# A change to a kernel

A Trainium2 kernel in Tile. Each change is traced through the code before it is run; then its result is given, and at the end why.

## The inputs

From the reference program:

~~~python
D_MODEL = 1024
BATCH = 1
SEQ = 256
DEPTH = 2
N_GROUPS = 4
GROUP_WIDTH = D_MODEL // N_GROUPS
MIX_WIDTH = N_GROUPS * GROUP_WIDTH
HEAD_DIM = 64
GROUP_HEADS = GROUP_WIDTH // HEAD_DIM
N_IN_SLICES = 10
ROPE_THETA = 10000.0
MOBA_BLOCK = 256
MOBA_TOPK = 3
MOBA_QCHUNK = 16
DILATED_CONFIGS = ((128, 1), (512, 4), (2048, 16))
GMLP_CHUNK = 128
GMLP_GROUPS = 4
CONV_WIDTH = 31
D_FF_DENSE = 2816
N_EXPERTS = 8
TOP_K = 2
D_FF_EXPERT = 3584
MOE_ROW_BLOCK = 256
N_DENSE_LAYERS = (DEPTH + 1) // 2
N_MOE_LAYERS = DEPTH // 2
NORM_EPS = 1e-6
NEG_INF = -1e30
ATTN_SCALE = HEAD_DIM ** -0.5
kernel_name = 'hybrid_moba_dilated_gmlp_conformer_moe_block'
~~~

The reference program's inputs, by name, type and shape:

~~~text
x: float32 [1, 256, 1024]
c: float32 [1, 1024]
positions: int32 [1, 256]
ada_w: float32 [2, 1024, 6144]
ada_b: float32 [2, 6144]
mix_pre_g: float32 [2, 1024]
mix_post_g: float32 [2, 1024]
ffn_pre_g: float32 [2, 1024]
ffn_post_g: float32 [2, 1024]
w_in: float32 [2, 1024, 2560]
w_out: float32 [2, 1024, 1024]
group_out_g: float32 [2, 4, 256]
gmlp_ws: float32 [2, 4, 128, 128]
gmlp_b: float32 [2, 4, 128]
conv_w: float32 [2, 31, 256]
conv_b: float32 [2, 256]
conv_ln_g: float32 [2, 256]
conv_ln_b: float32 [2, 256]
ffn_w_gate: float32 [1, 1024, 2816]
ffn_w_up: float32 [1, 1024, 2816]
ffn_w_down: float32 [1, 2816, 1024]
router_w: float32 [1, 1024, 8]
router_b: float32 [1, 8]
moe_w_gate: float32 [1, 8, 1024, 3584]
moe_w_up: float32 [1, 8, 1024, 3584]
moe_w_down: float32 [1, 8, 3584, 1024]
~~~

## The kernel

This version passes the check below. Parts that the changes do not touch are left out, as marked.

~~~python
import math
from contextlib import ExitStack, contextmanager
from functools import partial
import numpy as _np
import concourse.bass as bass
import concourse.tile as tile
from concourse import mybir
from concourse._compat import with_exitstack
F = mybir.dt.float32
FR = mybir.dt.float32r
I32 = mybir.dt.int32
AF = mybir.ActivationFunctionType
OP = mybir.AluOpType
P = 128
D = 1024
S = 256
KC = D // P
NL = 2
EPS = 1e-6
HD = 64
NE = 8
FF = 2816
FE = 3584
CW = 31
# ... lines 25 to 45 stand in the diff
               ("mix_post", NL * KC), ("ffn_post", NL * KC), ("group_g", NL * KC),
               ("conv_w", NL * 2 * CW), ("conv_b", NL * 2), ("gmlp_b", NL * 4), ("router", KC * NE),
               ("freq", 32)):
    VEC[_n] = (_o, _w)
    _o += _w
NV = _o
CON, CON2 = {}, {}
for _c, _l in ((CON, (("ident", P), ("ones", P), ("upper", P), ("iota", P), ("lower", NE * NE))),
# ... lines 54 to 59 left out
NCON, NCON2 = CON.pop(None), CON2.pop(None)
# ... lines 61 to 69 left out
def kernel_body(ctx: ExitStack, tc: tile.TileContext, a: dict):
    nc = tc.nc
    V, A, G, T, SY = nc.vector, nc.scalar, nc.gpsimd, nc.tensor, nc.sync
    const = ctx.enter_context(tc.tile_pool(name="const", bufs=1))
    rawp = ctx.enter_context(tc.tile_pool(name="rawp", bufs=RAW))
    hip = ctx.enter_context(tc.tile_pool(name="hip", bufs=HL))
    lop = ctx.enter_context(tc.tile_pool(name="lop", bufs=HL))
    small = ctx.enter_context(tc.tile_pool(name="small", bufs=3))
    mmp = ctx.enter_context(tc.tile_pool(name="mmp", bufs=4, space=bass.MemoryType.PSUM))
    trp = ctx.enter_context(tc.tile_pool(name="trp", bufs=2, space=bass.MemoryType.PSUM))
    accp = ctx.enter_context(tc.tile_pool(name="accp", bufs=2, space=bass.MemoryType.PSUM))
    gatep = ctx.enter_context(tc.tile_pool(name="gatep", bufs=1))
    sqp = ctx.enter_context(tc.tile_pool(name="sqp", bufs=1))
    hTp = ctx.enter_context(tc.tile_pool(name="hTp", bufs=1))
    early = ExitStack()
    pre = early.enter_context(tc.tile_pool(name="pre", bufs=1))
    rawp1 = early.enter_context(tc.tile_pool(name="rawp1", bufs=RAW1))
    con = const.tile([P, NCON], F, name="con")
# ... lines 88 to 90 left out
    rbias = const.tile([P, NE], F, name="rbias")
    posi = const.tile([P, 2], I32, name="posi")
    x = const.tile([P, 2, D], F, name="x")
    gw = pre.tile([P, NL, 4, P], F, name="gw")
    half_ = const.tile([P, 4], F, name="half")
# ... lines 96 to 99 left out
    def vc(n, i, w=KC):
        o = VEC[n][0] + i
        return vec[:, o:o + w]
    ident, ones = cn("ident"), cn("ones")
    def mm_t(name):
        return mmp.tile([P, 512], F, name=name, tag="mm")
    def tr_t(name):
        return trp.tile([P, 4, P], F, name=name, tag="tr")
    def acc_t(name):
        return accp.tile([P, 512], F, name=name, tag="acc")
    ring = {"n": 0, "pool": rawp1, "bufs": RAW1, "ready": []}
    def load(src):
        if ring["ready"]:
            return ring["ready"].pop(0)
        i = ring["n"] % (RAW + (ring["bufs"] if ring["pool"] else 0))
        ring["n"] += 1
        t = (rawp if i < RAW else ring["pool"]).tile([P, UN], F, name="raw", tag="raw")
        SY.dma_start(t, src)
        return t
    def part(raw, i, later=None):
        hi = hip.tile([P, HU], F, name="hi", tag="hi")
        lo = lop.tile([P, HU], F, name="lo", tag="lo")
        A.copy(fr(hi), raw[:, i * HU:(i + 1) * HU])
        def low():
            V.tensor_sub(fr(lo), raw[:, i * HU:(i + 1) * HU], hi)
        low() if later is None else later.append(low)
        return hi, lo
    def split(src):
        raw = load(src)
        return [part(raw, i) for i in range(2)]
    region = ExitStack()
    def order(engines):
        region.close()
        region.enter_context(tc.manual_schedule(engines=engines))
    done = []
    @contextmanager
    def behind():
        with ExitStack() as s:
            for ins in done:
                s.enter_context(tc.issue_after(ins.ins))
            yield
    units = []
    ahead = {"half": 0, "raw": None, "parts": {}, "taken": 0}
    def half(later=None):
        u, i = divmod(ahead["half"], 2)
        if u < len(units):
            if i == 0:
                ahead["raw"] = load(units[u])
            ahead["parts"].setdefault(u, []).append(part(ahead["raw"], i, later))
            ahead["half"] += 1
    def take():
        u = ahead["taken"]
        ahead["taken"] += 1
        return ahead["parts"].pop(u)
    def mms(todo):
        for ps, xh, xl, w, off, n, first, last in todo:
            hi, o = w[off // HU][0], off % HU
            T.matmul(ps, fr(xh), fr(hi[:, o:o + n]), start=first, stop=False)
            T.matmul(ps, fr(xl), fr(hi[:, o:o + n]), start=False, stop=False)
        for ps, xh, xl, w, off, n, first, last in todo:
            lo, o = w[off // HU][1], off % HU
            T.matmul(ps, fr(xh), fr(lo[:, o:o + n]), start=False, stop=last)
# ... lines 162 to 169 left out
    def meansq(dst, src, n, of):
        junk = sqp.tile([P, n], F, name="junk", tag="junk")
        return A.activation(junk, src, AF.Square, scale=of ** -0.5, accum_out=dst)
    sil = pre.tile([P, KC], F, name="sil")
    sil32 = pre.tile([P, KC, 32], F, name="sil32")
    sc = pre.tile([P, 2, 2, 32], F, name="sc")
    mod = const.tile([P, NL, 6, KC], F, name="mod")
    def silu_c():
        V.tensor_scalar(sil, vc("c", 0), 0.5, None, op0=OP.mult)
        th = small.tile([P, KC], F, name="cth", bufs=1)
        A.activation(th, sil, AF.Tanh)
        V.scalar_tensor_tensor(sil, th, 1.0, sil, op0=OP.add, op1=OP.mult)
        V.tensor_copy(sil32, sil[:, :, None].to_broadcast([P, KC, 32]))
    def angles():
        with tc.tile_pool(name="ang", bufs=1) as angp:
# ... lines 185 to 187 left out
            for b in range(2):
                V.tensor_scalar(ang[:, b, :], vc("freq", 0, 32), posf[:, b:b + 1], None, op0=OP.mult)
# ... lines 190 to 193 left out
            for i, ph in enumerate((0.25, 0.0)):
# ... lines 195 to 199 left out
                V.scalar_tensor_tensor(r, k, -C1, ang, op0=OP.mult, op1=OP.add)
                V.scalar_tensor_tensor(r, k, -C2, r, op0=OP.mult, op1=OP.add)
                V.scalar_tensor_tensor(r, k, -C3, r, op0=OP.mult, op1=OP.add)
                if i == 0:
# ... lines 204 to 217 stand in the diff
                raw = load(a["ada_w"][l, s, u])
                for j in range(2):
                    k = 2 * u + j
                    junk = spare["pool"].tile([P, D], F, name="ajunk", tag="ajunk", bufs=1)
                    V.tensor_tensor_reduce(junk, raw[:, j * D:(j + 1) * D], spare["sil"], 1.0, 0.0, OP.mult, OP.add,
                                           accum_out=mod[:, l, s, k:k + 1])
# ... lines 224 to 230 stand in the diff
            for j in range(2):
                for n in range(2):
                    o = 32 * (2 * j + n)
                    T.matmul(ps[o:o + 32, :], sil32[:, 2 * u + j, :], raw[:, j * D + n * 512:j * D + (n + 1) * 512],
                             start=u == 0, stop=u == 3, tile_position=(0, o))
            yield
        acc = sqp.tile([P, D], F, name="arow", tag="k4", bufs=2)
        A.copy(acc[:, :512], ps)
        yield
        tp = tr_t("aps2")
        for k in range(4):
            T.transpose(tp[:, k, :], acc[:, k * P:(k + 1) * P], ident)
# ... lines 243 to 249 stand in the diff
            ps = tr_t("gps")
            for k in range(4):
                dg = small.tile([P, P], F, name="diag", tag="diag")
                V.tensor_scalar(dg, ident, cols[:, 4 * n + k:4 * n + k + 1], None, op0=OP.mult)
                T.matmul(ps[:, k, :], ones, dg, start=True, stop=True)
            A.copy(g[:, n * 512:(n + 1) * 512], ps.rearrange("p a b -> p (a b)"))
    def gate_rows(l, s):
        g = gatep.tile([P, D], F, name="gate", tag="gate")
        in_rows(g, mod[:, l, s, :])
        return g
    def prenorm(l, f):
        hT = [hTp.tile([P, KC, S], F, name=f"hT{i}", tag=f"hT{i}") for i in range(2)]
        xn = {}
        def scale(b):
            st = small.tile([P, 4], F, name="pst", tag="pst")
            for n in range(2):
                sq = meansq(st[:, n:n + 1], x[:, b, n * 512:(n + 1) * 512], 512, D)
            rsqrt(st[:, 2:3], st[:, 0:1], 1, st[:, 1:2], EPS)
            xn[b] = sqp.tile([P, D], F, name="xn", tag="k4", bufs=2)
            for g in range(2):
                sl = slice(g * 512, (g + 1) * 512)
                ins = V.tensor_scalar(xn[b][:, sl], x[:, b, sl], st[:, 2:3], None, op0=OP.mult)
            return ins, sq
        def turn(b):
            hf = sqp.tile([P, KC, P], F, name="hfl", tag="k4", bufs=2)
            for g in range(2):
# ... lines 276 to 287 left out
                A.copy(fr(hT[0][sl]), fl)
                V.tensor_sub(fr(hT[1][sl]), fl, hT[0][sl])
        return hT, scale, turn
    def firstnorm(l, f, pool):
        hT, scale, _ = prenorm(l, f)
        xT = pool.tile([P, KC, S], F, name="xT0")
        def before():
            for b in range(2):
                st = small.tile([P, 4], F, name="pst", tag="pst")
                for n in range(2):
                    meansq(st[:, n:n + 1], x[:, b, n * 512:(n + 1) * 512], 512, D)
                rsqrt(st[:, 2:3], st[:, 0:1], 1, st[:, 1:2], EPS)
                xn = sqp.tile([P, D], F, name="xn", tag="k4", bufs=2)
                for g in range(2):
                    sl = slice(g * 512, (g + 1) * 512)
                    V.tensor_scalar(xn[:, sl], x[:, b, sl], st[:, 2:3], None, op0=OP.mult)
                for g in range(2):
# ... lines 305 to 307 left out
                    V.tensor_copy(xT[:, 4 * g:4 * g + 4, b * P:(b + 1) * P], ps)
        def after():
            for g in range(4):
                fl = sqp.tile([P, 2, S], F, name="fl", tag="k4", bufs=2)
# ... lines 312 to 322 left out
    def postnorm(b, y, g, out=None, beside=lambda: None):
        st = small.tile([P, 4], F, name="qst", tag="qst")
        tt = sqp.tile([P, D], F, name="pnt", tag="k4", bufs=2)
        for n in range(2):
            meansq(st[:, n:n + 1], y[n], 512, D)
            sl = slice((1 - n) * 512, (2 - n) * 512)
            V.tensor_mul(tt[:, sl], y[1 - n], g[:, sl])
        rsqrt(st[:, 2:3], st[:, 0:1], 1, st[:, 1:2], EPS)
        beside()
        for n in range(2):
            sl = slice(n * 512, (n + 1) * 512)
            V.scalar_tensor_tensor(x[:, b, sl], tt[:, sl], st[:, 2:3], x[:, b, sl], op0=OP.mult, op1=OP.add)
            if out is not None:
                SY.dma_start(out[:, sl], x[:, b, sl])
    def finish(scale, turn, fill, last, y, g):
# ... lines 338 to 344 left out
        for fn in fill[:F1]:
# ... lines 346 to 351 left out
        def rest():
# ... lines 353 to 355 left out
    def mixer(l, hT, pending, close, spare):
        with ExitStack() as s:
# ... lines 358 to 401 left out
            def taps():
                cg = [mp.tile([P, S], F, name=f"cg{h}") for h in range(2)]
                for t in range(CW):
                    for h in range(2):
# ... lines 406 to 408 left out
                        src = xp[:, h, t:t + S]
# ... lines 410 to 425 left out
            def cout_a(b):
# ... lines 427 to 430 left out
                st, mv, rs = at["cst"], at["cmv"], at["crs"]
# ... lines 432 to 485 left out
            def gmlp_a(b):
# ... lines 487 to 491 left out
                st, mv, rs, gel = at["gst"], at["gmv"], at["grs"], at["gel"]
# ... lines 493 to 515 left out
            def group_a(g, b):
                st = small.tile([P, 2], F, name="mst", tag="mst")
# ... lines 518 to 536 left out
            acc = {}
# ... lines 538 to 548 left out
            gt = {}
# ... lines 550 to 600 left out
            def last(b):
# ... lines 602 to 608 left out
    def dense(l, hT, pending, close, spare):
        with ExitStack() as s:
            fp = s.enter_context(tc.tile_pool(name="ffn", bufs=1))
            f2 = spare["pool"] = s.enter_context(tc.tile_pool(name="ffn2", bufs=2))
            aT = [fp.tile([P, FF // P, S], F, name=f"aT{i}") for i in range(2)]
            ps, res = {}, {}
            later = {}
            pos = {"j": 0}
            spare["sil"] = fp.tile([P, D], F, name="silr")
# ... lines 618 to 645 left out
            def silu(i, n, b, p):
                res[i, b] = f2.tile([P, 512], F, name="g_", tag="g_", bufs=4)
                A.activation(res[i, b][:, :n], p[:, :n], AF.Silu)
            def times(i, n, b, p):
                V.tensor_mul(res[i, b][:, :n], res[i, b][:, :n], p[:, :n])
            def turned(i, n, b):
# ... lines 652 to 655 left out
                A.copy(fr(aT[0][sl]), tp[:, :n // P, :])
                V.tensor_sub(fr(aT[1][sl]), tp[:, :n // P, :], aT[0][sl])
            for i in range(6):
                n = 512 if i < 5 else 256
                for m in range(2):
                    if i == m == 0:
# ... lines 662 to 664 left out
                        w.append(take())
                        slot()
                        gu(i, n, m, 1, 0, w[1])
                        pending()
# ... lines 669 to 677 left out
            acc = [[acc_t("dn") for _ in range(2)], [mm_t("dn2") for _ in range(2)]]
            nu = FF // S
            def dn(u, b, w):
                for j in range(2):
                    k = 2 * u + j
                    sl = (slice(None), k, slice(b * P, (b + 1) * P))
                    mms([(acc[b][n], aT[0][sl], aT[1][sl], w, j * D + n * 512, 512, k == 0, k == FF // P - 1)
# ... lines 685 to 691 left out
            def last(b):
# ... lines 693 to 696 left out
            return close(last, lambda b: acc[b], lambda: spare["gate"])
    lg = const.tile([P, 2, NE], F, name="lg")
    rx = const.tile([P, 2], F, name="rx")
    above = const.tile([P, 2, NE], F, name="above")
    sel = const.tile([P, 2, NE], F, name="sel")
    rank = const.tile([P, 2, NE], F, name="rank")
    wr = const.tile([P, KC, NE], F, name="wr")
    psr = {}
    def router(l):
        ws = pre.tile([P, KC, NE], F, name="ws")
        cs = pre.tile([P, NE], F, name="cs")
        w = vc("router", 0, KC * NE).rearrange("p (k e) -> p k e", k=KC)
        V.tensor_tensor(wr, w, mod[:, l, 4, :, None].to_broadcast([P, KC, NE]), op=OP.mult)
        V.tensor_tensor(ws, w, mod[:, l, 3, :, None].to_broadcast([P, KC, NE]), op=OP.mult)
        V.tensor_reduce(cs, ws.rearrange("p k e -> p e k"), axis=mybir.AxisListType.X, op=OP.add)
# ... lines 712 to 718 stand in the diff
        for g in range(2):
            for k in range(4):
                T.transpose(ps[g][:, k, :], x[:, b, (4 * g + k) * P:(4 * g + k + 1) * P], ident)
        sq = [lambda g=g: meansq(st[:, g:g + 1], x[:, b, g * 512:(g + 1) * 512], 512, D) for g in range(2)]
        sq[0]()
        beside()
        for g in range(2):
            (V.tensor_copy if g else A.copy)(psr["xt"][:, 4 * g:4 * g + 4, b * P:(b + 1) * P], ps[g])
        sq[1]()
        rsqrt(rx[:, b:b + 1], st[:, 0:1], 1, st[:, 1:2], EPS)
    def logits(b):
        if b == 0:
            psr["lg"] = acc_t("logits")
        p = psr["lg"][:, b * NE:(b + 1) * NE]
        for k in range(KC):
            T.matmul(p, psr["xt"][:, k, b * P:(b + 1) * P], wr[:, k, :], start=k == 0, stop=k == KC - 1)
        psr[b] = p
    def choose(b):
        V.scalar_tensor_tensor(lg[:, b, :], psr[b], rx[:, b:b + 1], rbias, op0=OP.mult, op1=OP.add)
        bc = [P, NE, NE]
        g2 = small.tile([P, 2, NE, NE], F, name="ge", tag="diag")
        ge, gt_ = g2[:, 0], g2[:, 1]
        l0, l1 = lg[:, b, None, :].to_broadcast(bc), lg[:, b, :, None].to_broadcast(bc)
        V.tensor_tensor(ge, l0, l1, op=OP.is_ge)
        V.tensor_tensor(gt_, l0, l1, op=OP.is_gt)
        V.tensor_tensor(ge, ge, cn("lower").rearrange("p (e f) -> p e f", e=NE), op=OP.mult)
        V.tensor_tensor(ge, ge, gt_, op=OP.max)
        V.tensor_reduce(above[:, b], ge, axis=mybir.AxisListType.X, op=OP.add)
        V.tensor_scalar(sel[:, b], above[:, b], 1.5, None, op0=OP.is_lt)
        if b == 0:
            psr["rank"] = acc_t("rank")
            T.matmul(psr["rank"][:, :NE], cn("upper"), sel[:, 0], start=True, stop=True)
            T.matmul(psr["rank"][:, NE:2 * NE], ones, sel[:, 0], start=True, stop=False)
        else:
# ... lines 753 to 773 stand in the diff
            ring.update(n=0, bufs=RAW2, pool=s.enter_context(tc.tile_pool(name="rawp2", bufs=RAW2)))
            ht = [ep.tile([P, 2, D], F, name=f"ht{i}") for i in range(2)]
            gat = ep.tile([P, 2, NE], F, name="gat")
            cnt = ep.tile([P, 1], I32, name="cnt")
            y = ep.tile([P, 2, D], F, name="y")
            def halves(b, n):
                sl = slice(n * 512, (n + 1) * 512)
                A.activation(fr(ht[0][:, b, sl]), x[:, b, sl], AF.Copy, scale=rx[:, b:b + 1])
                return lambda: V.scalar_tensor_tensor(fr(ht[1][:, b, sl]), x[:, b, sl], rx[:, b:b + 1], ht[0][:, b, sl],
                                                      op0=OP.mult, op1=OP.subtract)
            rp = s.enter_context(tc.tile_pool(name="route", bufs=1))
            m = rp.tile([P, 2], F, name="m")
            def weights():
                sf = sel.rearrange("p b e -> p (b e)")
                cps = tr_t("counts").rearrange("p a b -> p (a b)")
                T.matmul(cps[:, :2 * NE], ones, sf, start=True, stop=True)
                V.tensor_reduce(m, lg, axis=mybir.AxisListType.X, op=OP.max)
                V.tensor_tensor(gat, lg, m[:, :, None].to_broadcast([P, 2, NE]), op=OP.subtract)
                A.activation(gat, gat, AF.Exp)
                V.tensor_mul(gat, gat, sel)
                V.tensor_reduce(m, gat, axis=mybir.AxisListType.X, op=OP.add)
                V.reciprocal(m, m)
                V.tensor_tensor(gat, gat, m[:, :, None].to_broadcast([P, 2, NE]), op=OP.mult)
                V.tensor_copy(above.rearrange("p b e -> p (b e)"), cps[:, :2 * NE])
# ... lines 798 to 808 stand in the diff
                        fn()
                    if i + AHEAD < len(steps):
                        w[i + AHEAD] = take() if ahead["parts"] else split(steps[i + AHEAD][0])
                    if i < 0:
                        continue
                    _, use, follow = steps[i]
                    use(w.pop(i))
                    for delay, fn in follow:
                        if delay:
                            later.setdefault(i + delay, []).append(fn)
                        else:
                            fn()
# ... lines 821 to 831 stand in the diff
                        V.tensor_scalar(io, cn("iota"), float(base), None, op0=OP.add)
                    else:
                        io = cn("iota")
                    V.tensor_scalar(fr(oh[:, b, :]), io, rank[:, b, e:e + 1], sel[:, b, e:e + 1],
                                    op0=OP.is_equal, op1=OP.mult)
                def gather(tp, q, b, ks=range(4), js=range(2)):
                    for k in ks:
                        kk = 4 * q + k
                        for i in js:
                            T.matmul(tp[:, k, :], fr(ht[i][:, b, kk * P:(kk + 1) * P]), fr(oh[:, b, :]),
                                     start=k == i == b == 0, stop=k == 3 and i == b == 1)
                def modulate(tp, q, engine):
                    fl = sqp.tile([P, 4, P], F, name="fl", tag="k4", bufs=2)
                    for k in range(4):
                        sc_, sh_ = mod[:, l, 4, 4 * q + k:4 * q + k + 1], mod[:, l, 3, 4 * q + k:4 * q + k + 1]
                        if engine is V:
# ... lines 848 to 851 left out
                def parts(fl, q):
                    h_ = xe[:, 0, 4 * q:4 * q + 4, :]
                    A.copy(fr(h_), fl)
                    V.tensor_sub(fr(xe[:, 1, 4 * q:4 * q + 4, :]), fl, h_)
                def part(q):
# ... lines 857 to 859 left out
                    parts(modulate(tp, q, A), q)
                def route():
                    tp = [mm_t("xTp").rearrange("p (a b) -> p a b", a=4) for _ in range(2)]
# ... lines 863 to 865 left out
                    lo = [halves(b, n) for b in range(2) for n in range(2)]
                    half(low)
                    half(low)
                    lo[0]()
                    lo[1]()
# ... lines 871 to 873 left out
                    lo[2]()
                    ranks(1)
                    onehot(1)
                    lo[3]()
# ... lines 878 to 881 left out
                    parts(fl[0], 0)
                    parts(fl[1], 1)
                    low[1]()
                    for _ in range(3):
                        half()
                def back():
                    tp = tr_t("ohp")
                    for b in range(2):
                        T.transpose(tp[:, b, :], oh[:, b, :], ident)
                    for b in range(2):
                        T.matmul(tp[:, 2, :1], oh[:, b, :], gat[:, b, e:e + 1], start=b == 0, stop=b == 1)
                    A.copy(fr(ohT), tp[:, :2, :])
                    V.tensor_copy(gs, tp[:, 2, :1])
                return (xe, ohT, gs), [lambda: (onehot(0), onehot(1)), lambda: part(0), lambda: part(1), back, route]
            def scatter(acc, ohT, gs, end, fresh):
                eo = [sqp.tile([P, 2, 512], F, name=f"eo{j}", tag="k4", bufs=2) for j in range(2)]
                def weigh():
                    for n in range(2):
                        A.activation(fr(eo[0][:, n, :]), acc[n], AF.Copy, scale=gs)
                        V.scalar_tensor_tensor(fr(eo[1][:, n, :]), acc[n], gs, eo[0][:, n, :], op0=OP.mult,
                                               op1=OP.subtract)
                def add(b):
                    for n in range(2):
                        sp = end[b][n] if end else tr_t("scp").rearrange("p a b -> p (a b)")
                        for j in range(2):
                            T.matmul(sp, fr(ohT[:, b, :]), fr(eo[j][:, n, :]), start=j == 0 and not end, stop=j == 1)
                        yy = y[:, b, n * 512:(n + 1) * 512]
                        if fresh:
                            A.copy(yy, sp)
# ... lines 911 to 918 stand in the diff
                    steps.append((src, use, list(follow)))
                def start(e):
                    st["disp"][e], todo = dispatch(e, base)
                    return todo
                def up(e, i, m, u, h):
                    def use(w):
                        xe = st["disp"][e][0]
                        if u == 0:
                            h[m] = mm_t("egu")
                        for j in (0, 2):
                            mms([(h[m], xe[:, 0, 4 * u + jj, :], xe[:, 1, 4 * u + jj, :], w, jj * 512, 512,
# ... lines 930 to 936 stand in the diff
                def turn(h):
# ... lines 938 to 944 stand in the diff
                    V.tensor_sub(fr(h["aT"][1]), h["tp"], h["aT"][0])
                def down(e, i, u, h):
                    def use(w):
                        if i == u == 0:
                            st["acc"][e] = [acc_t("eacc") for _ in range(2)]
                        aT = h["aT"]
                        for j in range(2):
                            k = 4 * i + 2 * u + j
                            mms([(st["acc"][e][n], aT[0][:, 2 * u + j, :], aT[1][:, 2 * u + j, :], w, j * D + n * 512,
# ... lines 954 to 963 stand in the diff
                        e, i = tiles[n]
                        h = hs[n] = {}
                        for m in range(2):
                            for u in range(2):
                                follow = []
                                if u == 1:
# ... lines 970 to 984 stand in the diff
                                d = {}
# ... lines 986 to 1015 stand in the diff
                    for n in range(2):
# ... lines 1017 to 1034 stand in the diff
    units += [a["ffn_dn"][u] for u in range(FF // S)]
    units += [a["w_in"][1, n, u] for n in range(5) for u in range(2)] + [a["w_out"][1, g] for g in outs]
    units += [a["moe_gu"][m, 0, u] for m, u in ((0, 0), (0, 1), (1, 0))]
    def step(g):
        return lambda: next(g, None)
    def chain(*gs):
        for g in gs:
            yield from g
    order(MAN)
    SY.dma_start(vec, a["vec"])
    SY.dma_start(posi, a["pos"])
    silu_c()
    raws = [load(a["ada_w"][0, 1, u]) for u in range(4)]
    SY.dma_start(con, a["con"])
    for b in range(2):
        SY.dma_start(x[:, b, :], a["x"][b])
    angles()
    with tc.tile_pool(name="fnp", bufs=1) as fnp:
        hT, before, after = firstnorm(0, 0, fnp)
        ada = ada_t(0, 1, acc_t, raws)
        for _ in range(4):
            next(ada)
        before()
        next(ada)
        next(ada)
        for _ in ada_t(0, 0, acc_t):
            pass
        half()
        half()
        SY.dma_start(con2, a["con2"])
        SY.dma_start(gw, a["gmlp_w"])
        SY.dma_start(rows, bass.AP(tensor=a["rows"].tensor, offset=a["rows"].offset, ap=[[0, P], [1, NROW]]))
        SY.dma_start(rbias, bass.AP(tensor=a["router_b"].tensor, offset=a["router_b"].offset, ap=[[0, P], [1, NE]]))
        after()
        half()
        half()
    G.tensor_tensor(gw, gw, cn("tri")[:, None, None, :].to_broadcast([P, NL, 4, P]), op=OP.mult)
    ada = chain(ada_t(0, 2, mm_t), ada_t(0, 3, mm_t), ada_t(0, 4, acc_t))
    spare = {j: [step(ada)] for j in (5, 7, 9, 11, 12, 13, 14, 15, 16, 17, 18, 19, 20, 21, 22, 23, 24, 25)}
    spare[6] = [lambda: A.mul(rows, rows, 0.5)]
    nT, scale, turn = prenorm(0, 1)
# ... lines 1076 to 1098 stand in the diff
    c["ident"] = _np.eye(P)
    c["ones"] = _np.ones((P, P))
    c["upper"] = (i[:, None] < i[None, :])
    c["iota"] = _np.broadcast_to(i[None, :], (P, P))
    c["tri"] = (i[:, None] <= i[None, :])
# ... lines 1104 to 1107 left out
    c["lower"] = _np.broadcast_to(_np.tril(_np.ones((NE, NE)), -1).reshape(-1), (P, NE * NE))
    return [_np.concatenate([_np.asarray(c[n], _np.float32) for n in names], axis=1) for names in (CON, CON2)]
def _layout(inp):
# ... lines 1111 to 1113 left out
    out["x"] = g["x"].reshape(2, P, D)
    out["pos"] = _np.ascontiguousarray(g["positions"].reshape(2, P).T)
    cw = g["conv_w"].reshape(NL, CW, 2, P).transpose(3, 0, 2, 1).reshape(P, -1)
    vec = {"c": col(g["c"]), "ada_b": col(g["ada_b"]), "mix_pre": col(g["mix_pre_g"]), "ffn_pre": col(g["ffn_pre_g"]),
           "mix_post": col(g["mix_post_g"]), "ffn_post": col(g["ffn_post_g"]), "group_g": col(g["group_out_g"]),
           "conv_w": cw, "conv_b": col(g["conv_b"]), "gmlp_b": g["gmlp_b"].reshape(NL * 4, P).T,
           "router": g["router_w"].reshape(KC, P, NE).transpose(1, 0, 2).reshape(P, -1)}
# ... lines 1121 to 1125 left out
    out["router_b"] = g["router_b"].reshape(1, NE)
    out["gmlp_w"] = g["gmlp_ws"].transpose(3, 0, 1, 2)
    ada = g["ada_w"].reshape(NL, 4, 2, P, 6, D).transpose(0, 4, 1, 3, 2, 5).reshape(NL, 6, 4, P, UN)
    for l, s in ADA_V:
        w = g["ada_w"][l, :, s * D:(s + 1) * D].T.reshape(4, 2, P, D)
        ada[l, s] = w.transpose(0, 2, 1, 3).reshape(4, P, UN)
    out["ada_w"] = ada
    wi = g["w_in"].reshape(NL, D, 10, S)[:, :, [8, 9, 0, 1, 3, 4, 6, 7, 2, 5]]
    out["w_in"] = wi.reshape(NL, 2, 4, P, 5, 512).transpose(0, 4, 1, 3, 2, 5).reshape(NL, 5, 2, P, UN)
    out["w_out"] = g["w_out"].reshape(NL, 4, 2, P, D).transpose(0, 1, 3, 2, 4).reshape(NL, 4, P, UN)
    gu = []
    for n in ("ffn_w_gate", "ffn_w_up"):
        w = g[n][0]
        m = w[:, :2560].reshape(2, 4, P, 5, 512).transpose(3, 0, 2, 1, 4).reshape(10, P, UN)
        r = w[:, 2560:].reshape(KC, P, 256).transpose(1, 0, 2).reshape(1, P, UN)
        gu.append(_np.concatenate([m, r]))
    out["ffn_gu"] = _np.stack(gu)
    out["ffn_dn"] = g["ffn_w_down"][0].reshape(11, 2, P, D).transpose(0, 2, 1, 3).reshape(11, P, UN)
    gu = _np.empty((2, NE, 14, P, UN), _np.float32)
    for m, n in enumerate(("moe_w_gate", "moe_w_up")):
        gu[m].reshape(NE, 7, 2, P, 4, 512)[:] = g[n][0].reshape(NE, 2, 4, P, 7, 512).transpose(0, 4, 1, 3, 2, 5)
    out["moe_gu"] = gu
    out["moe_dn"] = g["moe_w_down"][0].reshape(NE, 14, 2, P, D).transpose(0, 1, 3, 2, 4).reshape(NE, 14, P, UN)
    return {k: _np.ascontiguousarray(v) for k, v in out.items()}
def kernel(**inputs):
    import concourse.bacc as _bacc
# ... lines 1152 to 1158 stand in the diff
        aps[name] = nc.dram_tensor(f"in_{name}_dram", v.shape, _mybir.dt.from_np(v.dtype), kind="ExternalInput").ap()
    aps["out"] = nc.dram_tensor("out_0_dram", (S, D), _mybir.dt.float32, kind="ExternalOutput").ap()
    with _tile.TileContext(nc) as tc:
        kernel_body(tc, aps)
    r = _run(nc, [arrays], core_ids=[0])
    return r.results[0]["out_0_dram"].reshape(1, S, D)
~~~

## The check

Each version is built for the chip and then run in the instruction-level simulator with its race detector on. The run must end, and the outputs must be finite and agree with the reference within bounds. A version can fail by a data race, a semaphore race, a deadlock, NaN or inf, wrong values, a read of memory that it has not written, or a refusal by the build. The simulator fills memory that was never written with NaN and refuses most reads of bytes that still belong to an earlier tile. Tile gives a tile its slot at its first write; tiles of one tag take their slots in the order in which the code first writes them, while other ready work may be reordered; a deadlock over slots is found when the kernel is built.

## Change 1, to the kernel above

~~~diff
--- before.py
+++ after.py
@@ -25,21 +25,21 @@
 UN = 2048
 HU = UN // 2
 RAW = 3
-RAW2 = 6
+RAW2 = 7
 HL = 6
 NPOOL = 12
 RAW1 = 1
 F1 = 2
 XC = 0
-R1 = 2
-R2 = 4
+R1 = 4
 CH = True
 LATE = 2
-OVER = 1
+OVER = 2
 AHEAD = 2
 MAN = {mybir.EngineType.Pool}
+ALL = {mybir.EngineType.Pool, mybir.EngineType.PE, mybir.EngineType.DVE, mybir.EngineType.Activation}
 BIG = 3.0e38
-ADA_V = tuple((1, s) for s in (0, 1, 3))
+ADA_V = tuple((1, s) for s in (0, 1, 3, 4))
 VEC = {}
 _o = 0
 for _n, _w in (("c", KC), ("ada_b", NL * 6 * KC), ("mix_pre", NL * KC), ("ffn_pre", NL * KC),
@@ -204,14 +204,14 @@
                     V.tensor_scalar(r, r, math.pi / 2, None, op0=OP.add)
                 V.tensor_scalar(r, r, 3.14159, -3.14159, op0=OP.min, op1=OP.max)
                 A.activation(sc[:, i], r, AF.Sin)
-    def ada_done(l, s, kept=None):
+    def ada_done(l, s):
         m = mod[:, l, s, :]
-        V.tensor_add(m, m, kept[:, 0] if kept is not None else vc("ada_b", (l * 6 + s) * KC))
+        V.tensor_add(m, m, vc("ada_b", (l * 6 + s) * KC))
         if s in (1, 4):
             V.scalar_tensor_tensor(m, m, 1.0, vc("mix_pre" if s == 1 else "ffn_pre", l * KC),
                                    op0=OP.add, op1=OP.mult)
         elif s in (2, 5):
-            V.tensor_mul(m, m, kept[:, 1] if kept is not None else vc("mix_post" if s == 2 else "ffn_post", l * KC))
+            V.tensor_mul(m, m, vc("mix_post" if s == 2 else "ffn_post", l * KC))
     def ada_v(l, ss):
         for s in ss:
             for u in range(4):
@@ -224,7 +224,7 @@
                 if u == 3:
                     ada_done(l, s)
                 yield
-    def ada_t(l, s, bank, raws=None, kept=None):
+    def ada_t(l, s, bank, raws=None):
         ps = bank("aps")
         for u in range(4):
             raw = raws[u] if raws else load(a["ada_w"][l, s, u])
@@ -243,7 +243,7 @@
         V.tensor_reduce(mod[:, l, s, :].rearrange("p (n k) -> p n k", n=2),
                         tp.rearrange("p k (j n c) -> p n k j c", j=2, n=2)[:, :, :, :, 0],
                         axis=mybir.AxisListType.X, op=OP.add)
-        ada_done(l, s, kept)
+        ada_done(l, s)
         yield
     def in_rows(g, cols):
         for n in range(2):
@@ -712,7 +712,7 @@
         cp = tr_t("cps").rearrange("p a b -> p (a b)")
         T.matmul(cp[:, :NE], ones, cs, start=True, stop=True)
         V.tensor_add(rbias, rbias, cp[:, :NE])
-        psr["xt"] = hTp.tile([P, KC, S], F, name="xt", tag="hT0")
+        psr["xt"] = hTp.tile([P, KC, S], F, name="xt", tag="hT1")
     def turnx(b, beside=lambda: None):
         st = small.tile([P, 4], F, name="rst", tag="pst")
         ps = [tr_t("rps") for _ in range(2)]
@@ -753,21 +753,17 @@
             T.matmul(psr["rank"][:, NE:2 * NE], cn("upper"), sel[:, 1], start=False, stop=True)
     def ranks(b):
         V.tensor_copy(rank[:, b], psr["rank"][:, b * NE:(b + 1) * NE])
-    def to_router(fill, last, y, g):
+    def to_router(last, y, g):
         last(0)
         postnorm(0, y(0), g())
         turnx(0)
         last(1)
-        order(None)
-        for fn in fill[:R1]:
-            fn()
+        order(ALL)
         logits(0)
-        for fn in fill[R1:R2]:
-            fn()
         postnorm(1, y(1), g(), None, lambda: choose(0) if CH else None)
         turnx(1, lambda: None if CH else choose(0))
         ranks(0)
-    def moe(l, last_ada):
+    def moe(l):
         with ExitStack() as s:
             ep = s.enter_context(tc.tile_pool(name="moe", bufs=1))
             e2 = s.enter_context(tc.tile_pool(name="moe2", bufs=2))
@@ -798,11 +794,13 @@
                 V.tensor_add(above[:, 0, :], above[:, 0, :], above[:, 1, :])
                 V.tensor_reduce(m[:, 0:1], above[:, 0, :], axis=mybir.AxisListType.X, op=OP.max)
                 V.tensor_copy(cnt, m[:, 0:1])
-            def pipeline(steps, before, late=None):
+            def pipeline(steps, before, late, cut):
                 w, later = {}, {}
                 for i in range(-AHEAD, len(steps)):
                     if i == late:
                         order(MAN)
+                    if i == cut:
+                        overflow([src for src, _, _ in steps[i + AHEAD:]])
                     if i == 1 - AHEAD:
                         before()
                     for fn in later.pop(i, []):
@@ -821,11 +819,13 @@
                 for i in sorted(later):
                     for fn in later[i]:
                         fn()
+            def own(tag, base):
+                return {"tag": tag + "o", "bufs": 1} if base else {"tag": tag}
             def dispatch(e, base):
-                oh = e2.tile([P, 2, P], F, name="disp", tag="disp")
-                ohT = e2.tile([P, 2, P], F, name="dispT", tag="dispT")
-                gs = e2.tile([P, 1], F, name="gs", tag="gs")
-                xe = hTp.tile([P, 2, KC, P], F, name="xT", tag=f"hT{(e + 1) % 2}")
+                oh = e2.tile([P, 2, P], F, name="disp", **own("disp", base))
+                ohT = e2.tile([P, 2, P], F, name="dispT", **own("dispT", base))
+                gs = e2.tile([P, 1], F, name="gs", **own("gs", base))
+                xe = hTp.tile([P, 2, KC, P], F, name="xT", tag=f"hT{(OVER + 1 if base else e) % 2}")
                 def onehot(b):
                     if base:
                         io = small.tile([P, P], F, name="io", tag="diag")
@@ -911,8 +911,9 @@
                         elif not end:
                             V.tensor_add(yy, yy, sp)
                 return [weigh, lambda: add(0), lambda: add(1)]
-            def experts(es, base, first=False, end=None):
+            def experts(base):
                 NT = FE // 512
+                es = range(NE)
                 steps = []
                 st = {"disp": {}, "acc": {}}
                 def step(src, use, follow=()):
@@ -930,7 +931,7 @@
                                   u + jj == 0, 4 * u + jj == KC - 1) for jj in (j, j + 1)])
                     return use
                 def silu(h):
-                    h["act"] = e2.tile([P, 512], F, name="act", tag="act")
+                    h["act"] = e2.tile([P, 512], F, name="act", **own("act", base))
                     A.activation(h["act"], h[0], AF.Silu)
                 def times(h):
                     V.tensor_mul(h["act"], h["act"], h[1])
@@ -938,7 +939,7 @@
                     tp = tr_t("etp")
                     for k in range(4):
                         T.transpose(tp[:, k, :], h["act"][:, k * P:(k + 1) * P], ident)
-                    h["aT"] = [e2.tile([P, 4, P], F, name=f"eT{j}", tag=f"eT{j}") for j in range(2)]
+                    h["aT"] = [e2.tile([P, 4, P], F, name=f"eT{j}", **own(f"eT{j}", base)) for j in range(2)]
                     h["tp"] = tp
                 def part(h):
                     A.copy(fr(h["aT"][0]), h["tp"])
@@ -954,10 +955,26 @@
                                   512, k == 0, k == FE // P - 1) for n in range(2)])
                     return use
                 def spread(e):
-                    for fn in scatter(st["acc"][e], *st["disp"][e][1:], st.get("end") if e == es[-1] else None,
-                                      first and e == es[0]):
+                    for fn in scatter(st["acc"][e], *st["disp"][e][1:], st.get("end") if e == NE - 1 else None,
+                                      e == base == 0):
                         yield fn()
-                tiles = [(e, i) for e in es for i in range(NT)]
+                if base:
+                    for e in range(NE):
+                        for fn in start(e)[:4]:
+                            fn()
+                        for i in range(NT):
+                            h = {}
+                            for m in range(2):
+                                for u in range(2):
+                                    up(e, i, m, u, h)(split(a["moe_gu"][m, e, 2 * i + u]))
+                            for fn in (silu, times, turn, part):
+                                fn(h)
+                            for u in range(2):
+                                down(e, i, u, h)(split(a["moe_dn"][e, 2 * i + u]))
+                        for _ in spread(e):
+                            pass
+                    return
+                tiles = [(e, i) for e in range(NE) for i in range(NT)]
                 hs = {}
                 for n in range(len(tiles) + 1):
                     if n < len(tiles):
@@ -970,15 +987,16 @@
                                     follow = [(1, lambda h=h: silu(h))] if m == 0 else [
                                         (1, lambda h=h: times(h)), (2, lambda h=h: turn(h)), (2, lambda h=h: part(h))]
                                 step(a["moe_gu"][m, e, 2 * i + u], up(e, i, m, u, h), follow)
-                        if i == NT - 3 and e != es[-1]:
+                        if i == NT - 3 and e != NE - 1:
                             d = {}
                             s0 = steps[-4][2]
-                            nx = es[es.index(e) + 1]
-                            s0.append((1, lambda d=d, nx=nx: d.update(todo=start(nx))))
+                            s0.append((1, lambda d=d, e=e: d.update(todo=start(e + 1))))
                             for t in range(4):
                                 s0.append((2 + t, lambda d=d, t=t: d["todo"][t]()))
                     if n:
                         e, i = tiles[n - 1]
+                        if (e, i) == (OVER, 0):
+                            cut = len(steps)
                         for u in range(2):
                             follow = []
                             if i == NT - 1 and u == 1:
@@ -986,30 +1004,27 @@
                                 follow = [(1, lambda d=d, e=e: d.update(g=spread(e)))]
                                 follow += [(t, lambda d=d: next(d["g"])) for t in (1, 2, 3)]
                             step(a["moe_dn"][e, 2 * i + u], down(e, i, u, hs[n - 1]), follow)
-                if end:
-                    steps[-1][2].insert(0, (0, lambda: st.update(end=end())))
+                steps[-1][2].insert(0, (0, lambda: st.update(end=sums())))
                 def begin():
-                    todo = start(es[0])
-                    if first:
-                        todo[4]()
-                        steps[0][2].append((1, weights))
-                    else:
-                        for fn in todo[:3]:
-                            fn()
-                    steps[0][2].append((2, todo[3]))
-                pipeline(steps, begin, LATE if first else None)
-            def overflow(then):
+                    todo = start(0)
+                    todo[4]()
+                    steps[0][2].extend([(1, weights), (2, todo[3])])
+                pipeline(steps, begin, LATE, cut)
+            def overflow(srcs):
+                region.close()
+                gt.append(gate_rows(l, 5))
                 pool, ready = ring["pool"], []
-                for m, u in ((0, 0), (0, 1), (1, 0), (1, 1), (0, 2), (0, 3)):
+                for src in srcs[:RAW2]:
                     t = pool.tile([P, UN], F, name="raw", tag="raw")
-                    SY.dma_start(t, a["moe_gu"][m, then, u])
+                    SY.dma_start(t, src)
                     ready.append(t)
                 ring["pool"] = None
                 over = nc.values_load(cnt[0:1, 0:1], min_val=0, max_val=S,
                                       skip_runtime_bounds_check_because="a count of tokens")
                 with tc.If(over > P):
-                    experts(list(range(NE)), P)
+                    experts(P)
                 ring.update(pool=pool, n=0, ready=ready)
+                order(MAN)
             def sums():
                 ps = [[mm_t("end") for _ in range(2)] for _ in range(2)]
                 for b in range(2):
@@ -1017,18 +1032,11 @@
                         T.matmul(ps[b][n], ident, y[:, b, n * 512:(n + 1) * 512], start=True, stop=False)
                 last.extend(ps)
                 return ps
-            last = []
-            experts(list(range(OVER + 1)), 0, True)
-            region.close()
-            for _ in range(2):
-                last_ada()
-            gt = gate_rows(l, 5)
-            overflow(OVER + 1)
-            order(MAN)
-            experts(list(range(OVER + 1, NE)), 0, end=sums)
+            last, gt = [], []
+            experts(0)
             region.close()
             for b in range(2):
-                postnorm(b, last[b], gt, a["out"][b * P:(b + 1) * P, :])
+                postnorm(b, last[b], gt[0], a["out"][b * P:(b + 1) * P, :])
     outs = (2, 3, 0, 1)
     units += [a["w_in"][0, n, u] for n in range(5) for u in range(2)] + [a["w_out"][0, g] for g in outs]
     units += [a["ffn_gu"][m, 2 * i + u] for i in range(6) for m in range(2) for u in range(2 if i < 5 else 1)]
@@ -1076,23 +1084,21 @@
     ada = ada_t(0, 5, acc_t)
     pending = mixer(0, hT, lambda: None, partial(finish, scale, turn, [step(ada)] * 4), spare)
     hT, scale, turn = prenorm(1, 0)
-    ada1 = ada_v(1, (0, 1, 3))
+    ada1 = ada_v(1, (0, 1, 3, 4))
     spare = {2 * i + 1: [step(ada if i in (6, 10) else ada1)] for i in range(33)}
     def gate():
         spare["gate"] = gate_rows(0, 5)
     ada2 = ada_t(1, 2, acc_t)
     spare[0] = [lambda: in_rows(spare["sil"], sil)]
     spare.setdefault(56, []).append(gate)
+    spare.setdefault(48, []).append(lambda: router(1))
     pending = dense(0, nT, pending, partial(finish, scale, turn, [step(ada2)] * 4), spare)
-    kept = const.tile([P, 2, KC], F, name="kept")
-    V.tensor_copy(kept[:, 0], vc("ada_b", 11 * KC))
-    V.tensor_copy(kept[:, 1], vc("ffn_post", KC))
-    ada4, ada5 = ada_t(1, 4, acc_t), ada_t(1, 5, mm_t, None, kept)
-    spare = {5: [step(ada2)], 8: [step(ada2)], 21: [step(ada4)] * 2, 22: [step(ada4)] * 2,
-             23: [half], 24: [step(ada4), step(ada4)], 25: [lambda: router(1)]}
-    mixer(1, hT, pending, partial(to_router, [step(ada5)] * 4), spare)
+    ada5 = ada_t(1, 5, acc_t)
+    spare = {5: [step(ada2)], 8: [step(ada2)], 21: [step(ada5)] * 2, 22: [step(ada5)] * 2, 23: [half], 24: [half],
+             25: [step(ada5)] * 2}
+    mixer(1, hT, pending, to_router, spare)
     early.close()
-    moe(1, step(ada5))
+    moe(1)
 def _constants():
     i = _np.arange(P)
     c = {}
@@ -1152,7 +1158,7 @@
     import concourse.tile as _tile
     from concourse import mybir as _mybir
     from concourse.bass_utils import run_bass_kernel_spmd as _run
-    nc = _bacc.Bacc("TRN2", target_bir_lowering=False, num_devices=1)
+    nc = _bacc.Bacc("TRN2", target_bir_lowering=False, num_devices=1, dynamic_dma_scratch_size=1024)
     arrays, aps = {}, {}
     for name, v in _layout(inputs).items():
         arrays[f"in_{name}_dram"] = v
~~~

### Trace

1. The diff in order.
 - Constants: RAW2 6→7, OVER 1→2, ALL added, R1 changed, ADA_V gains (1,4).
 - `ada_done`, `ada_t`: the `kept` argument goes.
 - `router`: `xt` moves to tag hT1.
 - `to_router`: fills go; `order(ALL)` replaces `order(None)`.
 - `pipeline`: calls `overflow` at step `cut`.
 - `own`: tags dispo, dispTo, gso, acto, eT0o, eT1o with one buffer; `xe` tag parity flips.
 - `experts(base)`: one pipeline over 8 experts, with a plain loop for the base pass.
 - `overflow`: computes the gate, preloads 7 raws, runs the If.
 - Spare tables: `router(1)` to dense slot 48, `ada5` to mixer slots 21, 22, 25, `half` also at 24.
 - Bacc: `dynamic_dma_scratch_size=1024`.

2. Is mod for (1,3) and (1,4) written before `router(1)` reads it? `ada_v` yields once per u, so four s give 16 trips. Slots are 2i+1, with i = 6 and 10 given to `ada`. Trips fall on i = 0–5 (6), 7–9 (9), 11–17 (16); the last is slot 35. Slot 48 is even, so `setdefault` makes it, and 35 < 48. `_layout` loops over ADA_V, so the (1,4) weights get the transposed form that `ada_v` reads. Closed.

3. Is (1,5) finished before its uses go away? `ada_t` has 4 + 1 + 1 yields. Slots 21, 22 and 25 give 2 + 2 + 2 = 6, so `ada_done` runs in the mixer, ahead of `early.close()`. That removes the need for `kept`. The acc bank is held from slot 21 to 25, but its sixteen matmuls are all traced by 22 and the evacuating `A.copy` reads only what they wrote. No cycle is visible, though the mixer's own acc uses are left out.

4. Does `xt` on hT1 collide? `router` now calls `hTp.tile` during dense, but after `prenorm(1, 0)` made its tiles. First writes come in the order mixer hT1, then `xt` in `turnx(0)`, after the mixer's projections. Expert 0's `xe` takes tag hT0 and expert 1's hT1. The latter is traced at step follow-ups, after `xt` served `route`. The flip is consistent.

5. Where is `cut`? After trip n of the outer loop, steps = 4(n+1) + 2n. After n = 14 this is 88; at n = 15 four ups make 92, and `tiles[14]` = (2,0), so cut = 92. Step 92 is the first down of expert 2. Its `eacc` pair is created in `use` at 92, after `overflow`. Expert 1's last down is step 87; its spread runs at 88, 88, 89, 90. Both acc banks are therefore free for the base pass.

6. What else lives across the If? Tile 15 = (2,1) has ups 88–91; silu at 90, times at 92. `overflow` precedes `later.pop(92)`, so one `egu` bank and one `act` stay live. mm has 4 banks and the base pass needs 2 at a time. `act`, `eT*`, `disp`, `dispT` and `gs` of the main pass are kept apart by `own`. Expert 2's `xe` holds hT0; base uses (2+1)%2 = hT1, whose last user, expert 1, ended its ups at step 85 or before. Expert 3 dispatches only at tile (2,4). tr: tile 14's turn and part ran at 87. No accumulation group is open.

7. Can hi/lo starve? `w` holds steps 92 and 93: 4 of HL = 6. A base `split` needs 2, uses them at once in `up` or `down`, and frees them for the next. Two remaining slots suffice. Raws: the base pass sets pool to None and cycles through rawp's 3; the raws of 92 and 93 were already split.

8. Do preloaded raws match the steps? `steps[i + AHEAD:]` at 92 starts at 94, the next step the loop splits. Seven DMAs fill rawp2's 7 buffers, and `ready` pops in order. During the If `ring["ready"]` is already empty, so base loads fetch their own sources. After it n = 0 resumes with rawp. Closed.

9. Base arithmetic: `e == base == 0` is false for base 128, so `y` is added to, not overwritten. `st.get("end")` is None there, so sp comes from tr with start true. In the main pass the delay-0 follow of the last step sets `end` before spread. `cnt` is written by `weights` near step 1, long before 92. `gt` and `last` are bound before `experts(0)`; `gt[0]` is filled at cut.

10. Does the extra `half` at 24 upset the order of moe units? The three units match steps 0–2, and `half` is guarded by `u < len(units)`. `take` must find two full parts at step 0, so an earlier second half only helps. `route` needs two entries in `low`; its first two calls still append unless 5 halves were done before. A raw still unread across `early.close()` must not be in rawp1: loads ahead are 48 ada + 61 units = 109, so the first two moe units take ring indices 1 and 2, both rawp. The mixer's own halves are left out.

11. `order(ALL)` keeps program order on PE, DVE, Activation and Pool. In `postnorm(1)` both meansq reads and both multiplies of y precede `beside` = `choose(0)`, which alone needs the logits. No cycle.

12. Space: growth is 8192 (raw) + 1024 + 1024 + 32 + 2048 + 2·2048 = 16416 bytes, less 64 for `kept`. The scratch of 16 KiB falls to 1 KiB, freeing 15360: net about 992 bytes. Visible peak before, in KiB: rawp 24, hi/lo 48, x 8, hTp 16, gate 4, sqp 10, small and constants about 5; moe: ht 16, y 8, e2 16, rawp2 48. That is about 203 of the 208 the Trainium skill's SBUF page gives. After: about 219 of 223. The exact byte total cannot be formed, as lines 88–90 are left out. Visible DMAs are on SP, and the skill's DMA page puts descriptor rings in SBUF only for the software path, so the small scratch has no printed user.

13. Weighing: no certain fault is found. The riskiest new access is the base pass's `xe` on hT1 beside the live expert 2, closed by `tag=f"hT{(OVER + 1 if base else e) % 2}"`. Space and left-out mixer lines remain as smaller risks. The forecast is that the version passes.

Verdict before the run: it passes the check (chance of passing: 77 in 100).

### Result

The version deadlocked.

~~~text
DeadlockException: Deadlock detected!
Tile disp_18498 (needed by I-18524, InstTensorScalarPtr from kernel.py::835) is waiting for a slot of tag 'disp' (without tag= or offset=, a tile's tag is its name) of pool 'moe2' (bufs=2); all of that tag's slots are held by disp_16284, disp_17391.
Tile hi_7104 (needed by I-7036, BassTileConditionalBlock from kernel.py::1024) is waiting for a slot of tag 'hi' (without tag= or offset=, a tile's tag is its name) of pool 'hip' (bufs=6); only 4 of that tag's slots are held (by hi_6942, hi_6946, hi_6965, hi_6969), but this control-flow block can't start until as many are free as its body uses.
Tile raw_16162 (needed by I-16163, InstDMACopy from kernel.py::117) is waiting for a slot of tag 'raw' (without tag= or offset=, a tile's tag is its name) of pool 'rawp2' (bufs=7); all of that tag's slots are held by raw_7015, raw_7017, raw_7019, raw_7021, raw_7023, raw_7025, raw_7027.
If the tiles on a line above must be live at the same time, raise bufs= for their tag or give some of them another tag.
  line 1167, in kernel: with _tile.TileContext(nc) as tc:
~~~

## Trying a fix

The second line is the `tc.If` in `overflow`: its body needs more `hi` slots than the two left of six. The held four are the two splits in `w`, steps 92 and 93. Step 7 counted two as enough because the body frees them in turn, but the block reserves what its body uses, likely all six. The `disp` and `raw_16162` waits are work behind the block; the seven held raws are its preloads. Calling `overflow` at `cut` inside `pipeline` set this off: before, it ran with the pipeline drained. `lo` has the same slip, and `mm` may have it, where tile 15's second `egu` stays live until `times`. Draining these at the cut suffices; separate base buffers would cost scarce space. The preloads then start at step 92.

~~~diff
--- before.py
+++ after.py
@@ -800,11 +800,13 @@
                     if i == late:
                         order(MAN)
-                    if i == cut:
-                        overflow([src for src, _, _ in steps[i + AHEAD:]])
                     if i == 1 - AHEAD:
                         before()
                     for fn in later.pop(i, []):
                         fn()
-                    if i + AHEAD < len(steps):
+                    if i == cut:
+                        overflow([src for src, _, _ in steps[i:]])
+                        for j in range(i, i + AHEAD):
+                            w[j] = split(steps[j][0])
+                    if i + AHEAD < len(steps) and not cut <= i + AHEAD < cut + AHEAD:
                         w[i + AHEAD] = take() if ahead["parts"] else split(steps[i + AHEAD][0])
                     if i < 0:
~~~

At the cut `w` is empty and `times` has read the last `egu`, so all `hi`, `lo` and `mm` slots can come free. Of expert 2's tiles, what stays live sits on tags the base pass does not use: `act`, `eT0`, `eT1`, `dispT`, `gs` and hT0. After the block, steps 92 to 94 take six `hi`, the usual peak. No tile is added. SBUF space and the left-out lines remain as risks, so passing is likely but not sure. Chance of passing: 80 in 100.

The patched version passed the check.

The run confirms that the block can be placed once `w` is empty and `times` has run. It does not show whether the body wants all six `hi`, nor whether the `mm` half was needed: no run tested the halves alone, and the patched version was not run on a chip. The patch cures the wait. It gives up splitting steps 92 and 93 ahead of the block, and the seven preloads end at step 98 instead of 100.

## Why change 1 failed

The rule that decides is in the message: the block cannot start until as many slots are free as its body uses. The matmuls that release the held slots, `use(w.pop(i))` at steps 92 and 93, write expert 2's `eacc` tiles, which the code first writes after the `eacc` tiles of the block's body; tiles of one tag take their slots in that order, so the block waits on work that stands behind it. Before the change `overflow` ran between two `experts` calls, when the first had used up its `w` and the second had split nothing.

On a chip. The build stops while the instructions are being ordered, so no program exists and nothing reaches a chip.

The trace in hindsight. Step 7 failed: "A base `split` needs 2, uses them at once ... Two remaining slots suffice." It counted four of six held correctly, then took it to be enough that the body frees its slots in turn; the message asks that as many as the body uses be free before the block starts. The printed `part`, called by every `split` in the body, asks for a new `hi` each time.

Step 6 used the same reasoning for PSUM: one `egu` bank held of four, "the base pass needs 2 at a time". Under the message's rule that was a possible second obstacle; it is not in the message and was not run alone. The patched version lacks it, since `times` runs before `overflow`. For the failing version the counts in steps 5 and 8 hold: cut = 92, and the preloads start at step 94.

To carry over. When a Tile control-flow block, such as a conditional, stands where earlier tiles are still in use, list for each tag the slots held by tiles that the body does not use and whose last use has to come after the block, and compare what remains with the number of that tag's slots that the body uses, not with what is live at one moment inside it.
